# A change to a kernel

A Trainium2 kernel in raw Bass. Each change is traced through the code before it is run; then its result is given, and at the end why.

## The inputs

From the reference program:

~~~python
D_MODEL = 1024
BATCH = 1
SEQ = 512
DEPTH = 1
D_FF = 2816
ROPE_THETA = 10000.0
NORM_EPS = 1e-6
Q_BLOCK = 128
H_A = 8
Q_LORA = 384
KV_LORA = 256
D_NOPE = 64
D_ROPE_A = 32
D_V_A = 64
H_IDX = 8
D_IDX = 32
TOPK_MAX = 256
DIL_PAIRS = ((128, 1), (512, 4), (2048, 16))
N_GROUPS_B = 3
H_B = 4
D_HEAD_B = 64
N_MOD = 9
COLS = (Q_LORA, KV_LORA, D_ROPE_A, D_IDX, H_IDX, 3 * N_GROUPS_B * H_B * D_HEAD_B, 2 * D_MODEL)
D_IN = sum(COLS)
WIDTH_A = H_A * D_V_A
WIDTH_B = H_B * D_HEAD_B
D_MIX = D_MODEL
EPS = 1e-6
MLA_HEADS = 8
MLA_QK_NOPE = 64
MLA_QK_ROPE = 32
MLA_QK_DIM = MLA_QK_NOPE + MLA_QK_ROPE
MLA_V_DIM = 64
MLA_Q_RANK = 256
MLA_KV_RANK = 128
MLA_WIDTH = MLA_HEADS * MLA_V_DIM
ATTN_BLOCK = 128
RET_HEADS = 8
RET_HEAD_DIM = 64
RET_WIDTH = RET_HEADS * RET_HEAD_DIM
RET_CHUNK = 128
IN_SPLITS = (
    MLA_Q_RANK,
    MLA_KV_RANK,
    MLA_QK_ROPE,
    RET_WIDTH, RET_WIDTH, RET_WIDTH, RET_WIDTH,
)
IN_COLS = sum(IN_SPLITS)
PEER_HEADS = 8
PEER_N_KEYS = 128
def setup_inputs(seed=0):
    out = dict(first_inputs(seed))
    for name, value in second_inputs(seed + 1).items():
        if name != "x":
            out[name + "_2"] = value
    return out
def setup_inputs(seed=0):
    import zlib
    import numpy as np
    out = dict(_drawn_inputs(seed))
    spreads = {}
    factors = {'g_pre_ffn2': 2.712,
     'g_post_ffn2': 3.287,
     'g_q_norm_2': 8.0,
     'g_kv_norm_2': 5.061,
     'g_ret_norm_2': 18.271,
     'g_final_2': 7.821,
     'g_norm2_2': 5.245}
    for name, (base, spread) in spreads.items():
        noise = np.random.default_rng([zlib.crc32(name.encode()), seed]).standard_normal(out[name].shape)
        drawn = base * np.exp(spread * noise) if base else spread * noise
        out[name] = __import__('jax').numpy.asarray(drawn.astype(out[name].dtype))
    for name, factor in factors.items():
        out[name] = (out[name] * factor).astype(out[name].dtype)
    return out
~~~

## The kernel

This version passes the check below. Parts that the changes do not touch are left out, as marked.

~~~python
from contextlib import ExitStack
import numpy as np
import concourse.bass as bass
from concourse import mybir
F32 = mybir.dt.float32
F32R = mybir.dt.float32r
I32 = mybir.dt.int32
U32 = mybir.dt.uint32
ALU = mybir.AluOpType
ACT = mybir.ActivationFunctionType
AX = mybir.AxisListType
P = 128
S = 512
D = 1024
TT = S // P
# ... lines 16 to 24 left out
IDX = 32
# ... lines 26 to 39 left out
PH, NKEY, KH, PK = 8, 128, 128, 16
# ... lines 41 to 57 left out
        at = sum(x.shape[1] for x in parts)
# ... lines 59 to 90 left out
class Chain:
    def __init__(self, eng, sem):
        self.eng, self.sem, self.n = eng, sem, 0
    def __call__(self, ins):
        self.n += 1
        ins.then_inc(self.sem, 1)
        self.eng.wait_ge(self.sem, self.n)
def root_mean(nc, b, act, stat, n, squares, count, rooted):
    act.wait_ge(squares, count)
    nc.scalar.activation(stat, stat, ACT.Sqrt, scale=1.0 / n, bias=b.const("eps")).then_inc(rooted, 1)
class Bufs:
    def __init__(self, nc):
        self.nc, self.sems = nc, []
    def sem(self, name):
        self.sems.append(self.nc.alloc_semaphore(name))
        return self.sems[-1]
    def split_pair(self, own, name, chunks):
        return [own.enter_context(self.nc.sbuf_tensor(f"{name}_{part}", [P, chunks, S], F32R)) for part in ("hi", "lo")]
# ... lines 109 to 115 left out
    for _ in range(n):
# ... lines 117 to 121 left out
class WeightStream:
    def __init__(self, nc, b, own, tag, raw):
        self.nc, self.raw = nc, raw
        self.first = None
        self.hi = own.enter_context(nc.sbuf_tensor(f"{tag}_w_hi", [P, 2, SLOT], F32R))
        self.lo = own.enter_context(nc.sbuf_tensor(f"{tag}_w_lo", [P, 2, SLOT], F32R))
# ... lines 128 to 131 left out
    def load(self, sp, n, j, srcs, first=False):
        if not first:
            sp.wait_ge(self.lo_done, n - 1)
        for at, k, src in srcs:
# ... lines 136 to 169 left out
            def _(sp):
                sp.dma_start(pos_i[0:TT, :], d["positions"].rearrange("a (i p) -> (a i) p", p=P)).then_inc(pos_in, 16)
                sp.dma_start(pos_i[TT:2 * TT, :],
                             d["positions_2"].rearrange("a (i p) -> (a i) p", p=P)).then_inc(pos_in, 16)
                sp.dma_start(b.consts[:, :], d["const_pack"][:, 0:CONSTS["keys"][0]]).then_inc(const_in, 16)
                prefetch(sp, range(0, 1))
                sp.wait_ge(vec_in, 16 * n_vec_dma)
                prefetch(sp, range(1, EARLY_SLOTS))
# ... lines 178 to 240 left out
def add_chunk(nc, b, dve, w, acc, c_at, part, before, terms=DC):
# ... lines 242 to 251 left out
        ins = mm(nc, ps[:, bass.ds(col + q, 1)], acc[:, q * P:(q + 1) * P], b.const("ones")[:, 0:1], True, True)
# ... lines 253 to 259 left out
    src, at = (d["w_mod"], n) if n < EARLY_1 else (d["w_ada_2"], n - EARLY_1)
    rows = src.rearrange("a (k p) n -> p (a k) n", p=P)
# ... lines 262 to 272 left out
        chain = b.sem("mod_chain")
        with nc.Block() as block:
            @block.sync
            def _(sp):
                sp.dma_start(b.x[:, :, :], d["x"].rearrange("a (i p) n -> p (a i) n", p=P)).then_inc(x_in, 16)
                for n in range(NSLOT, N):
                    sp.wait_ge(summed, n - NSLOT + 1)
                    load_early(sp, d, w, w_in, n)
                sp.wait_ge(x_in, 16)
# ... lines 282 to 310 left out
        self.rows = [d[name].rearrange("a (k p) n -> p (a k) n", p=P) for name in ("w_mod", "w_ada_2")]
# ... lines 312 to 318 left out
    def load(self, sp, block, c, j, at, first=False):
# ... lines 320 to 323 left out
    def add(self, dve, block, c, j, pair, first=False):
# ... lines 325 to 335 left out
        for block, lo, hi, at in ((0, 0, LATE_1, EARLY_1 * MOD_COLS),
                                  (1, LATE_1, LATE_1 + LATE_2, NMOD1 + EARLY_2 * MOD_COLS)):
# ... lines 338 to 347 left out
        chain = b.sem("gates_chain")
# ... lines 349 to 386 left out
            def _(act):
                for n in range(12):
                    act.wait_ge(row_up, n + 1)
                    nc.scalar.activation(b.rows[:, n // 2, (n % 2) * 512:(n % 2) * 512 + 512], b.ps[:, 1 + n % 2, :],
                                         ACT.Copy).then_inc(row_out, 1)
def stage_norm_turn(nc, b, tag, scale_at, shift_at, h_hi, h_lo, keep_tokens=None, prefetch=None, squared=False):
    xs = b.tok
    squares = b.sem(f"{tag}_squares")
    rooted = b.sem(f"{tag}_rooted")
    rstd = b.sem(f"{tag}_rstd")
# ... lines 397 to 405 left out
            def _(sp):
                for n in range(2):
                    load(sp, n)
# ... lines 409 to 447 left out
        def _(pool):
            for k in range(0, DC, 2):
                pool.wait_ge(hi_done, k + 1)
                nc.gpsimd.tensor_tensor(h_lo[:, k, :], b.feat[:, k, :], h_hi[:, k, :], ALU.subtract)
# ... lines 452 to 471 left out
        def _(act):
            for src, hi, _lo in chunks:
                nc.scalar.activation(hi, src, ACT.Copy).then_inc(hi_done, 1)
        @block.vector
        def _(dve):
            for n, (src, hi, lo) in enumerate(chunks):
                dve.wait_ge(hi_done, n + 1)
                nc.vector.tensor_tensor(lo, src, hi, ALU.subtract)
def stage_post_norm(nc, b, tag, row):
    squares = b.sem(f"{tag}_squares")
    rooted = b.sem(f"{tag}_rooted")
    rstd = b.sem(f"{tag}_rstd")
    gated = b.sem(f"{tag}_gated")
    added = [b.sem(f"{tag}_added_by_{name}") for name in ("gpsimd", "vector")]
    ON_POOL = 2
    stat = b.post_stat[:, :]
# ... lines 488 to 491 left out
        def _(act):
            for i in range(TT):
                nc.scalar.activation(scratch(i), b.tok[:, i, :], ACT.Square,
                                     accum_out=b.post_stat[:, i:i + 1]).then_inc(squares, 1)
            root_mean(nc, b, act, stat, D, squares, TT, rooted)
            for i in range(TT):
                act.wait_ge(added[i >= ON_POOL], i % ON_POOL + 1)
                nc.scalar.activation(scratch(i), b.x[:, i, :], ACT.Square, accum_out=b.stat[:, i:i + 1])
# ... lines 500 to 511 left out
        def _(pool):
            for i in range(ON_POOL):
                pool.wait_ge(gated, i + 1)
                nc.gpsimd.tensor_tensor(b.x[:, i, :], b.x[:, i, :], b.tok[:, i, :], ALU.add).then_inc(added[0], 1)
def gate_up_slot(ws, sp, n, j, wg, wu, at, first=False):
# ... lines 517 to 535 left out
        y_up = b.sem(f"{tag}_y_up")
# ... lines 537 to 713 left out
            def _(sp):
                for n, (src, nk, _l, _s) in enumerate(jobs):
                    if n >= slots:
                        sp.wait_ge(up, (n - slots + 1) * TT)
                    width = src.shape[-1]
                    sp.dma_start(w[:, n % slots, 0:nk, 0:width],
                                 src.rearrange("(k p) n -> p k n", p=P)).then_inc(w_in[n % slots], 16)
# ... lines 721 to 734 left out
            def _(act):
                for n, (src, _n, _l, stores) in enumerate(jobs):
                    for i in acts:
                        act.wait_ge(up, n * TT + i + 1)
                        for dst, ps in stores(i, b.ps[:, (n % 2) * TT + i, 0:src.shape[-1]]):
                            ins = nc.scalar.activation(dst, ps, ACT.Copy)
                        ins.then_inc(out_act, 1)
# ... lines 742 to 792 left out
            def _(sp):
                for m in range(first, n_slots):
                    job_slot(ws, sp, jobs, m)
            @block.scalar
            def _(act):
                for m in range(n_slots + 2):
                    if first <= m < n_slots:
                        ws.round(act, m, m % 2, 16 * (m // 2 + 1), HALF * width[m // 2], m < 2)
                    if m >= 2 and m % 2 == 0 and add_row is None:
                        evacuate(act, m // 2 - 1, (0, 2), lambda dst, ps: nc.scalar.activation(dst, ps, ACT.Copy), out_act)
# ... lines 803 to 814 left out
                def _(pool):
                    for n in range(len(jobs)):
                        at = slice(n * 512, (n + 1) * 512)
                        for i in range(TT):
                            pool.wait_ge(out_dve, n * TT + i + 1)
                            nc.gpsimd.tensor_tensor(b.x[:, i, at], b.x[:, i, at], b.tok[:, i, at], ALU.add)
# ... lines 821 to 837 left out
def stage_turn(nc, b, tag, jobs):
    NB = 8
# ... lines 840 to 842 left out
    with nc.Block() as block:
        @block.tensor
        def _(pe):
            ident = b.const("identity")
            for n, (src, f, _d, _s) in enumerate(jobs):
                if n >= NB:
                    pe.wait_ge(out_act if n % 2 == 0 else out_dve, (n - NB) // 2 + 1)
                for i in range(TT):
                    ins = nc.tensor.transpose(b.ps[0:f, n % NB, i * P:(i + 1) * P], src(i), ident)
                ins.then_inc(turned, 1)
        @block.scalar
        def _(act):
            for n, (_src, f, dst, scale) in enumerate(jobs):
                if n % 2 == 0:
                    act.wait_ge(turned, n + 1)
                    nc.scalar.activation(dst, b.ps[0:f, n % NB, :], ACT.Copy,
                                         scale=1.0 if scale is None else scale).then_inc(out_act, 1)
# ... lines 860 to 869 left out
def stage_norm_rope(nc, b, tag, norms, ropes, copies=(), decays=()):
    with ExitStack() as own:
        size = 768
        tmp = own.enter_context(nc.sbuf_tensor(f"{tag}_tmp", [P, 4, size], F32))
        stat = own.enter_context(nc.sbuf_tensor(f"{tag}_stat", [P, max(1, len(norms)), TT], F32))
        squares = b.sem(f"{tag}_squares")
        chain = b.sem(f"{tag}_chain")
# ... lines 877 to 879 left out
        rooted = b.sem(f"{tag}_rooted")
# ... lines 881 to 883 left out
        with nc.Block() as block:
            @block.scalar
            def _(act):
                for n, (t, w) in enumerate(norms):
                    for i in range(TT):
                        nc.scalar.activation(b.tok[:, i, n * 512:n * 512 + w], t(i), ACT.Square,
                                             accum_out=stat[:, n, i:i + 1]).then_inc(squares, 1)
                for n, (t, w) in enumerate(norms):
                    root_mean(nc, b, act, stat[:, n, :], w, squares, TT * len(norms), rooted)
# ... lines 893 to 916 left out
            def _(pool):
                for n, (x1, x2, cos, sin) in enumerate(ropes):
                    nc.gpsimd.tensor_tensor(view(3, x1), x1, sin, ALU.mult).then_inc(second, 1)
                    pool.wait_ge(first, n + 1)
                    pool.wait_ge(second, n + 1)
                    nc.gpsimd.tensor_tensor(x2, view(2, x1), view(3, x1), ALU.add).then_inc(done, 1)
                    pool.wait_ge(done, n + 1)
def stage_attention(nc, b, tag, items, width, scale, beside=None):
    N = len(items)
    with ExitStack() as own:
# ... lines 927 to 930 left out
        total = own.enter_context(nc.sbuf_tensor(f"{tag}_total", [P, N], F32))
        inverse = own.enter_context(nc.sbuf_tensor(f"{tag}_inverse", [P, N], F32))
# ... lines 933 to 946 left out
        with nc.Block() as block:
# ... lines 948 to 981 left out
            def _(dve):
                for n in range(N + 1):
                    if n < N:
                        _p, bias, w, _v, _d = items[n]
# ... lines 986 to 1003 left out
            def _(act):
                for n in range(N + 2):
                    if n < N:
# ... lines 1007 to 1010 left out
                        nc.scalar.activation(prob[:, n % 2, 0:w], neg[:, n % 2, 0:w], ACT.Exp, bias=neg_max[:, n:n + 1],
                                             scale=-1.0, accum_out=total[:, n:n + 1]).then_inc(exp_done, 1)
# ... lines 1013 to 1020 left out
                    if m >= 0:
                        act.wait_ge(value_up, m + 1)
                        act.wait_ge(inverted, m + 1)
                        nc.scalar.activation(items[m][4], value_ps(m), ACT.Copy,
                                             scale=inverse[:, m:m + 1]).then_inc(value_out, 1)
def stage_index_scores(nc, b, q_idx_t, k_idx_t, w_idx, score, bias):
    FILL = -1e37
    items = [(i, h) for i in range(1, TT) for h in range(HEADS)]
    with ExitStack() as own:
# ... lines 1030 to 1032 left out
        added = b.sem("idx_added")
        with nc.Block() as block:
            @block.tensor
            def _(pe):
                for n, (i, h) in enumerate(items):
                    if n >= 4:
                        pe.wait_ge(relu_done, n - 3)
                    at = 32 * (h % 4)
                    mm(nc, b.ps[:, n % 4, 0:(i + 1) * P], q_idx_t[at:at + 32, h // 4, i * P:(i + 1) * P],
                       k_idx_t[at:at + 32, 0:(i + 1) * P], True, True).then_inc(up, 1)
            @block.scalar
            def _(act):
                for n, (i, h) in enumerate(items):
                    act.wait_ge(up, n + 1)
                    if n >= 2:
                        act.wait_ge(added, n - 1)
                    nc.scalar.activation(relu[:, n % 2, 0:(i + 1) * P], b.ps[:, n % 4, 0:(i + 1) * P], ACT.Relu,
                                         scale=IDX ** -0.5).then_inc(relu_done, 1)
# ... lines 1051 to 1070 left out
        self.nc, self.score, self.bias = nc, score, bias
        self.best = own.enter_context(nc.sbuf_tensor("idx_best", [P, 2, 8], F32))
        self.sem = b.sem("select_chain")
        self.link = None
# ... lines 1075 to 1077 left out
        self.link = self.link or Chain(dve, self.sem)
# ... lines 1079 to 1088 left out
def stage_gated_up(nc, b, d, h, o_a, o_b, z):
# ... lines 1090 to 1093 left out
    with ExitStack() as own:
# ... lines 1095 to 1102 left out
        with nc.Block() as block:
            @block.sync
            def _(sp):
                for m in range(DC):
                    ws.load(sp, 2 * m, 0, [(g * DC * P, DC, w_in_v[:, :, C_GATE + g * D + m * P:C_GATE + g * D + (m + 1) * P])
                                           for g in range(2)], m == 0)
                    ws.load(sp, 2 * m + 1, 1, [(0, KA, up_a[:, :, m * P:(m + 1) * P]),
                                               (KA * P, KB, up_b[:, :, m * P:(m + 1) * P])], m == 0)
# ... lines 1111 to 1161 left out
            def _(pool):
                for m in range(DC):
                    z_m = part[:, m % 2, 0, :]
                    pool.wait_ge(read, 2 * (m + 1))
                    nc.gpsimd.tensor_tensor(z_m, z_m, part[:, m % 2, 1, :], ALU.add).then_inc(z_sum, 1)
# ... lines 1167 to 1169 left out
def stage_retention(nc, b, q_t, k_t, v, y):
    with ExitStack() as own:
# ... lines 1172 to 1174 left out
        y_up = b.sem("ret_y_up")
        y_out = b.sem("ret_y_out")
        mask = b.const("decay_mask")
        with nc.Block() as block:
            @block.tensor
            def _(pe):
# ... lines 1181 to 1189 left out
                def sums(h):
# ... lines 1191 to 1198 left out
                    ins.then_inc(y_up, 1)
# ... lines 1200 to 1205 left out
            def _(dve):
                for h in range(HEADS):
                    if h >= 2:
                        dve.wait_ge(y_up, h - 1)
# ... lines 1210 to 1215 left out
            def _(act):
                for h in range(HEADS):
                    act.wait_ge(y_up, h + 1)
                    nc.scalar.activation(y[:, :, h * DH:(h + 1) * DH],
                                         b.ps[:, 4 + h % 2, 0:TT * DH].rearrange("p (i c) -> p i c", c=DH),
                                         ACT.Copy).then_inc(y_out, 1)
def stage_retention_norm(nc, b, y, gate):
    with ExitStack() as own:
# ... lines 1224 to 1226 left out
        chain = b.sem("ret_norm_chain")
        silu_done = b.sem("ret_silu")
        squares = b.sem("ret_squares")
        rooted = b.sem("ret_rooted")
# ... lines 1231 to 1234 left out
        with nc.Block() as block:
            @block.scalar
            def _(act):
                nc.scalar.activation(gate, gate, ACT.Silu).then_inc(silu_done, 1)
                root_mean(nc, b, act, mean[:, :], DH, squares, 1, rooted)
            @block.vector
            def _(dve):
# ... lines 1242 to 1246 left out
                link(nc.vector.tensor_reduce(var[:, :].rearrange("p (i h) -> p i h", h=HEADS), s3, AX.X, ALU.add))
                nc.vector.tensor_copy(mean[:, :], var[:, :]).then_inc(squares, 1)
                dve.wait_ge(rooted, 1)
                link(nc.vector.reciprocal(mean[:, :], mean[:, :]))
# ... lines 1251 to 1257 stand in the diff
    TD = ND * P
    OWN = TT - 1
    NB = NKEY
    BATCH = 4
    PER_TILE = P // BATCH
    BATCHES = ND * PER_TILE
# ... lines 1264 to 1266 left out
    HOTS = 4
    QUAD = 4
# ... lines 1269 to 1278 stand in the diff
    BESIDE = (4, 4, 2)
    whole_at = [max(n for n, (tile, _q) in enumerate(ORDER) if tile == i) + 1 for i in range(TT)]
# ... lines 1281 to 1284 left out
    v_blocks = d["expert_v_blocks"]
# ... lines 1286 to 1289 left out
    out_row = b.tok[:, OWN, :]
    feat = b.feat[:, :, :].rearrange("p a n -> p (a n)")
    u_raw = feat.rearrange("p (j o k c) -> p j o k c", j=2, o=2, k=DC)
    rows4 = b.rows[:, 0:4, :].rearrange("p a n -> p (a n)")
    q_ring = rows4[:, 0:4 * S].rearrange("p (j t) -> p j t", j=4)
    sub_keys = rows4[:, 4 * S:4 * S + 2 * KH].rearrange("p (g c) -> p g c", g=2)
    sub_keys_t = rows4[:, 4 * S + 2 * KH:4 * S + 4 * KH].rearrange("p (g c) -> p g c", g=2)
    gates_in = rows4[:, 0:2 * CHUNKS * QUAD * CHUNK].rearrange("p (j c q t) -> p j c q t", j=2, c=CHUNKS, q=QUAD)
# ... lines 1298 to 1304 stand in the diff
            k = min(-(-2 * NE * reached // sum(units)), 2 * NE) - n
            if n < NE:
                k = min(k, NE - n)
            if out and n == NE and NE - 1 in out[-1]:
# ... lines 1309 to 1314 left out
    dots_end = next(c for c in range(NB) if NE - 1 in steps[c])
    sums_at = dots_end + 2
    with ExitStack() as own:
        def sb(name, shape, dt=F32):
            return own.enter_context(nc.sbuf_tensor(name, shape, dt))
# ... lines 1320 to 1326 stand in the diff
        u_hi, u_lo = (sb(f"expert_u_{part}", [P, 2, DC, P], F32R) for part in ("hi", "lo"))
        w_hi, w_lo = (sb(f"expert_w_{part}", [P, 2, TD], F32R) for part in ("hi", "lo"))
        v_hi, v_lo = (sb(f"expert_v_{part}", [P, 2, D], F32R) for part in ("hi", "lo"))
        stage = [x[:, 0:NB * CHUNK].rearrange("p (k t) -> p k t", t=CHUNK)
                 for x in (rows4, b.x[:, :, :].rearrange("p a n -> p (a n)"))]
        top = sb("peer_top", [P, G, PK])
        top_i = sb("peer_top_i", [P, G, PK], U32)
# ... lines 1334 to 1363 left out
        chain = b.sem("peer_route_chain")
        routed = b.sem("peer_routed")
        x_kept = b.sem("residual_kept")
        x_back = b.sem("residual_back")
# ... lines 1368 to 1382 left out
        v_in = [b.sem(f"expert_v_in{j}") for j in range(2)]
        v_hi_done = b.sem("expert_v_hi_done")
# ... lines 1385 to 1390 left out
        y_up = b.sem("expert_y_up")
# ... lines 1392 to 1397 stand in the diff
                def load_q(p):
# ... lines 1399 to 1401 left out
                def load_u(a):
                    p = (G + a) // 2
                    sp.wait_ge(u_lo_done, 2 * p - 2)
                    sp.dma_start(u_raw[:, p % 2, :, :, :], u_blocks[a // 2]).then_inc(u_in[p % 2], 16)
                def load_v(c):
# ... lines 1407 to 1413 stand in the diff
                    sp.dma_start(gates_in[:, q % 2, :, :, :].rearrange("p c q t -> p c (q t)"),
                                 kept_gates[(KEPT // QUAD + q) % (NB // QUAD)]).then_inc(gate_in[q % 2], 16)
# ... lines 1416 to 1418 left out
                def load_dots(a):
                    v = NB + a
                    sp.wait_ge(w_lo_done, v - NS - KEPT + 1)
# ... lines 1422 to 1432 left out
                for a in range(0, AHEAD, 2):
                    for k in (a, a + 1):
                        if k < KEPT:
# ... lines 1436 to 1443 stand in the diff
                load_gates(0)
                load_gates(1)
                for k in range(NS):
                    sp.wait_ge(dots_kept[k], 16 * (KEPT // NS))
                sp.dma_start(b.x[:, :, :], kept_x).then_inc(x_back, 16)
                for c in range(NB):
                    a = AHEAD + c + 4
                    if c % 2 == 0 and a < NB:
                        load_u(a)
                    if c % 2 and c + 3 < NB:
                        load_v(c + 3)
                    if c % QUAD == QUAD - 1 and c // QUAD + 2 < NB // QUAD:
                        load_gates(c // QUAD + 2)
# ... lines 1457 to 1462 stand in the diff
                    pool.wait_ge(u_hi_done, n + 1)
                    nc.gpsimd.tensor_tensor(u_lo[:, n % 2, :, :], u_raw[:, n // 2 % 2, n % 2, :, :], u_hi[:, n % 2, :, :],
                                            ALU.subtract).then_inc(u_lo_done, 1)
                def gather(k):
                    r = k % RING
                    if k >= RING:
                        pool.wait_ge(row_used, k - RING + 1)
# ... lines 1470 to 1479 left out
                for n in range(G + FIRST):
                    u_rest(n)
                done = FIRST
                for i in range(ND):
                    for n in range(i * PER_TILE, (i + 1) * PER_TILE):
                        weigh_marks(n)
# ... lines 1486 to 1495 stand in the diff
                    for k in steps[c]:
                        if k + RING < 2 * NE:
                            gather(k + RING)
            @block.vector
            def _(dve):
                link = Chain(dve, chain)
# ... lines 1502 to 1520 left out
                def best_pairs(i, q):
# ... lines 1522 to 1528 left out
                    rows = {h: cand[:, h % HS, :, :].rearrange("p a c -> p (a c)") for h in heads}
# ... lines 1530 to 1561 left out
                    nc.vector.tensor_tensor(w3, best[:, hs, :], best_ps.to_broadcast([P, HS, PK]),
                                            ALU.subtract).then_inc(routed, 1)
                    dve.wait_ge(routed, ORDER.index((i, q)) + 1)
# ... lines 1565 to 1586 left out
                def weigh(m):
# ... lines 1588 to 1592 left out
                    else:
                        dve.wait_ge(dots_back[v % NS], 16 * ((v - NB) // NS + 1))
                    w = slots[v % NS].rearrange("p (c t) -> p c t", t=CHUNK)
                    nc.vector.tensor_tensor(w, w, gates_in[:, q % 2, :, m % QUAD, :], ALU.mult).then_inc(weighed, 1)
                def w_rest(m):
                    dve.wait_ge(w_hi_done, m + 1)
                    nc.vector.tensor_tensor(w_lo[:, m % 2, :], slots[(KEPT + m) % NS], w_hi[:, m % 2, :],
# ... lines 1600 to 1606 stand in the diff
                    dve.wait_ge(row_in[r], 16 * (k // RING + 1))
                    if k >= NE:
                        dve.wait_ge(row_used, k)
                    if k < NE:
                        ins = nc.vector.tensor_tensor_reduce(row_ring[r], row_ring[r], h2, 1.0, 0.0, ALU.mult, ALU.add,
# ... lines 1612 to 1617 left out
                    ins.then_inc(row_used, 1)
# ... lines 1619 to 1621 left out
                dve.wait_ge(keys_up, 2)
                at, listed_tiles, marked = BEFORE, 0, 0
# ... lines 1624 to 1630 stand in the diff
                            while marked < i * PER_TILE + (k + 1) * PER_TILE // part_of:
                                marks_of(marked)
                                marked += 1
                    at += BESIDE[i]
# ... lines 1635 to 1640 stand in the diff
                for m in range(NB):
                    if m + 1 < NB:
                        weigh(m + 1)
                        v_rest(m + 1)
                    if m == sums_at:
                        dve.wait_ge(own_gelu, 1)
                        dve.wait_ge(listed, TT)
                        link(nc.vector.tensor_tensor(act_w[:, :], act_w[:, :], lists[:, OWN % 2, 2, :], ALU.mult))
                    for n, k in enumerate(steps[m]):
                        own_step(k)
                        if n == 0 and m + 1 < NB:
# ... lines 1652 to 1660 stand in the diff
                    act.wait_ge(u_in[n // 2 % 2], 16 * (n // 4 + 1))
                    if n >= 2:
                        act.wait_ge(q_up, min(n - 1, G))
                        if n - 2 >= G:
                            act.wait_ge(dot_up, n - 1 - G)
                    nc.scalar.activation(u_hi[:, n % 2, :, :].rearrange("p k c -> p (k c)"),
                                         u_raw[:, n // 2 % 2, n % 2, :, :].rearrange("p k c -> p (k c)"),
                                         ACT.Copy).then_inc(u_hi_done, 1)
                def v_round(m):
# ... lines 1670 to 1676 stand in the diff
                        act.wait_ge(y_up, m - 1)
                    nc.scalar.activation(w_hi[:, m % 2, :], slots[(KEPT + m) % NS], ACT.Copy).then_inc(w_hi_done, 1)
                def gelu(a):
                    act.wait_ge(dot_up, a + 1)
                    if a >= NS + KEPT:
                        act.wait_ge(w_lo_done, a - NS - KEPT + 1)
                    elif a >= NS:
                        act.wait_ge(dots_kept[a % NS], 16 * (a // NS))
                    nc.scalar.activation(slots[a % NS], b.ps[:, 6 + a % 2, 0:TD], ACT.Gelu).then_inc(gelu_done, 1)
                def q_cols(g):
# ... lines 1687 to 1689 left out
                    nc.scalar.activation(q_ring[:, g % 4, :], b.ps[:, 6 + g % 2, :], ACT.Copy).then_inc(q_out, 1)
                def score_cols(g):
                    act.wait_ge(s_up, g + 1)
                    nc.scalar.activation(s[:, :, g, :], b.ps[:, g % 2, :].rearrange("p (i k) -> p i k", i=TT),
                                         ACT.Copy).then_inc(s_out, 1)
                def list_cols(i):
                    act.wait_ge(list_up, i + 1)
                    nc.scalar.activation(lists_t[:, i, :, :].rearrange("p a t -> p (a t)"), b.ps[:, 4, 0:3 * P],
                                         ACT.Copy).then_inc(list_out, 1)
                def exps(i):
                    act.wait_ge(routed, whole_at[i])
                    nc.scalar.activation(lists[:, i % 2, 2, :], lists[:, i % 2, 2, :], ACT.Exp).then_inc(exp_done, 1)
                def gate_cols(n):
# ... lines 1703 to 1708 left out
                    dst = stage[c % 2][:, :, q * BATCH:(q + 1) * BATCH].rearrange("p k t -> p t k")
                    nc.scalar.activation(dst, b.ps[:, gate_banks[n % 4], :].rearrange("p (t k) -> p t k", t=BATCH),
                                         ACT.Copy).then_inc(gate_out, 1)
# ... lines 1712 to 1717 left out
                nc.scalar.activation(iota_ps, b.const("iota"), ACT.Copy).then_inc(keys_up, 1)
                act.wait_ge(sub_up, 1)
                nc.scalar.activation(sub_keys_t.rearrange("p g k -> p (g k)"), b.ps[:, 5, 0:2 * P],
                                     ACT.Copy).then_inc(sub_out, 1)
                for g in range(G):
                    q_cols(g)
                    u_round(g + 2)
                    if g >= 1:
                        score_cols(g - 1)
                score_cols(G - 1)
# ... lines 1728 to 1735 stand in the diff
                done = FIRST
                for i in range(ND):
                    if i:
                        list_cols(i)
                    for n in range(i * PER_TILE, (i + 1) * PER_TILE):
                        gate_cols(n)
                        if (n + 1) % EVERY[i] == 0:
                            gelu(done)
                            u_round(G + done + 2)
                            done += 1
# ... lines 1746 to 1751 stand in the diff
                    if m and AHEAD + m + 1 < NB:
                        u_round(G + AHEAD + m + 1)
                    if m + 1 < NB:
                        v_round(m + 1)
# ... lines 1756 to 1767 stand in the diff
                def queries(g):
                    j, out = g % 2, b.ps[:, 6 + g % 2, :]
# ... lines 1770 to 1787 left out
                def dots_of(a):
                    j, out = a % 2, b.ps[:, 6 + a % 2, 0:TD]
                    if a < 2:
                        pe.wait_ge(q_out, G - 1 + a)
                    else:
                        pe.wait_ge(gelu_done, a - 1)
                    pe.wait_ge(u_hi_done, G + a + 1)
# ... lines 1795 to 1797 left out
                    pe.wait_ge(u_lo_done, G + a + 1)
# ... lines 1799 to 1801 left out
                def sums_of(m):
# ... lines 1803 to 1805 left out
                    for i in range(ND):
                        tok = slice(i * P, (i + 1) * P)
                        for half in range(2):
# ... lines 1809 to 1815 stand in the diff
                        ins = nc.tensor.transpose(b.ps[:, 4, n * P:(n + 1) * P], lists[:, i % 2, n, :], ident)
                    ins.then_inc(list_up, 1)
# ... lines 1818 to 1841 left out
                done = FIRST
                for i in range(ND):
                    if i:
                        turn_lists(i)
                    for n in range(i * PER_TILE, (i + 1) * PER_TILE):
                        gates(n)
# ... lines 1848 to 1858 stand in the diff
    jobs = []
    for at in (slice(0, 512), slice(512, D)):
# ... lines 1861 to 1901 stand in the diff
    out = []
# ... lines 1903 to 1908 left out
def mixer_one(nc, b, d):
    w_in = d["w_in"].rearrange("a k n -> (a k) n")
    HQ = GRP * HB
    with ExitStack() as mix:
# ... lines 1913 to 1916 left out
        with ExitStack() as dil:
# ... lines 1918 to 1943 left out
            with ExitStack() as att:
                qk_t = att.enter_context(nc.sbuf_tensor("dil_qk_t", [P, HQ, S], F32))
                bias = att.enter_context(nc.sbuf_tensor("dil_bias", [P, TT, S + 2 * P], F32))
                o = att.enter_context(nc.sbuf_tensor("dil_o", [P, TT, HB * DH], F32))
                bias_in = b.sem("dil_bias_in")
                with nc.Block() as block:
                    @block.sync
                    def _(sp):
                        sp.dma_start(bias[:, :, :], d["dilated_bias"].rearrange("p (r n) -> p r n", r=TT)).then_inc(bias_in, 16)
                        sp.wait_ge(bias_in, 16)
# ... lines 1954 to 1976 left out
                    def _(pe):
                        for k in range(2):
                            for r in range(TT):
                                ins = nc.tensor.transpose(b.ps[:, k, r * P:(r + 1) * P], o[:, r, k * P:(k + 1) * P],
                                                          b.const("identity"))
                            ins.then_inc(o_up, 1)
                    @block.vector
                    def _(dve):
                        for k in range(2):
                            dve.wait_ge(o_up, k + 1)
                            nc.vector.tensor_copy(ob_t[:, k, :].rearrange("p (n r) -> p r n", r=TT),
                                                  b.ps[:, k, :].rearrange("p (r n) -> p r n", r=TT))
        with ExitStack() as dsa:
# ... lines 1990 to 2035 left out
            with ExitStack() as att:
                bias = att.enter_context(nc.sbuf_tensor("dsa_bias", [P, TT, S], F32))
# ... lines 2038 to 2040 left out
                    def _(dve):
                        nc.vector.tensor_scalar(wi[:, :, :], lat[:, :, C_WI:C_WI + HEADS], float(HEADS ** -0.5), None, ALU.mult)
# ... lines 2043 to 2055 left out
def latent_attention(nc, b, tag, q_t, k_t, v, bias, o_t, beside=None):
# ... lines 2057 to 2067 left out
def mixer_two(nc, b, d):
    w_in = d["w_in_2"].rearrange("a k n -> (a k) n")
    with ExitStack() as mix:
# ... lines 2071 to 2106 left out
        with ExitStack() as mla:
# ... lines 2108 to 2145 left out
            with ExitStack() as att:
                bias = att.enter_context(nc.sbuf_tensor("mla_bias", [P, S + P], F32))
                with nc.Block() as block:
                    @block.vector
                    def _(dve):
                        nc.vector.memset(bias[:, 0:S - P], 0.0)
                        nc.vector.tensor_copy(bias[:, S - P:S], b.const("causal_bias"))
                latent_attention(nc, b, "mla", q_t, k_t, v, lambda i: bias[:, S - (i + 1) * P:S], y_t[:, 0:4, :])
# ... lines 2154 to 2164 stand in the diff
    with ExitStack() as ctx:
        def sb(name, shape, dt=F32):
            return ctx.enter_context(nc.sbuf_tensor(name, shape, dt))
        b.consts = sb("consts", [P, CONSTS["keys"][0]])
        b.x = sb("residual", [P, TT, D])
        b.tok = sb("tok", [P, TT, D])
        b.feat = sb("feat", [P, DC, S])
        b.feat_slots = b.feat[:, :, :].rearrange("p (j a) n -> p j (a n)", j=2)
        b.rows = sb("gate_rows", [P, 6, D])
# ... lines 2174 to 2179 left out
        b.stat = sb("stat", [P, TT])
        b.post_stat = sb("post_stat", [P, TT])
        b.ps = ctx.enter_context(nc.psum_tensor("ps", [P, 8, 512], F32))
        def const(name):
            at, n = CONSTS[name]
            return b.consts[:, at:at + n]
        b.const = const
# ... lines 2187 to 2198 left out
        if upto >= 3:
            b.end_of_part()
            ffn(nc, b, "ffn2", 2, 6, d["w_gate2"], d["w_up2"], d["w_down2"], 2)
        if upto >= 4:
            b.end_of_part()
# ... lines 2204 to 2212 stand in the diff
        "w_ada_2", "b_ada_2", "g_norm1_2", "w_in_2", "g_q_norm_2", "w_uq_2", "g_kv_norm_2", "w_ukv_2",
        "g_ret_norm_2", "w_out_2", "g_norm2_2", "w_query_2", "sub_keys_2", "expert_u_2", "expert_v_2",
# ... lines 2215 to 2238 left out
~~~

## The check

Each version is built for the chip and then run in the instruction-level simulator with its race detector on. The run must end, and the outputs must be finite and agree with the reference within bounds. A version can fail by a data race, a semaphore race, a deadlock, NaN or inf, wrong values, a read of memory that it has not written, or a refusal by the build. The simulator fills memory that was never written with NaN and refuses most reads of bytes that still belong to an earlier tile.

## Change 1, to the kernel above

~~~diff
--- before.py
+++ after.py
@@ -1251,7 +1251,7 @@
                 link(nc.vector.tensor_tensor(y3, y3, mean[:, :].unsqueeze(2).to_broadcast(full), ALU.mult))
                 dve.wait_ge(silu_done, 1)
                 link(nc.vector.tensor_tensor(gate, gate, y[:, :, :], ALU.mult))
-def stage_peer(nc, b, d, h):
+def stage_peer(nc, b, d, h, out):
     G = 2 * PH
     NE = PH * PK
     ND = TT - 1
@@ -1269,10 +1269,11 @@
     RING = 4
     SHARES, HS = 4, 2
     NS = 8
-    FIRST = 6
+    FIRST = 10
+    LAST = 6
     EVERY = (2, 2, 4)
-    AHEAD = FIRST + sum(PER_TILE // e for e in EVERY)
-    KEPT = 40
+    AHEAD = FIRST + sum(PER_TILE // e for e in EVERY) + LAST
+    KEPT = 48
     ORDER = ((0, 0), (1, 0), (0, 1), (0, 2), (1, 1), (0, 3), (1, 2), (1, 3), (2, 0), (2, 1),
              (2, 2), (2, 3), (3, 0), (3, 1), (3, 2), (3, 3))
     BEFORE = 6
@@ -1298,7 +1299,7 @@
     dense = b.tok[:, 0:ND, :].rearrange("p a n -> p (a n)")
     slots = [dense[:, k * TD:(k + 1) * TD] for k in range(NS)]
     def own_steps():
-        units = [2 if AHEAD + c < NB else 1 for c in range(NB - 4)] + [0] * 4
+        units = [5 if AHEAD + c < NB else 2 for c in range(NB - 6)] + [0] * 6
         out, n, reached = [], 0, 0
         for c in range(NB):
             reached += units[c]
@@ -1320,7 +1321,7 @@
         s = sb("peer_s", [P, TT, G, NKEY])
         flat_s = s[:, :, :, :].rearrange("p i g k -> p i (g k)")
         row_ring = [flat_s[:, 2 + r // 2, (r % 2) * D:(r % 2 + 1) * D] for r in range(RING)]
-        v_raw = flat_s[:, 0:2, :].rearrange("p j (o n) -> p j o n", o=2)
+        v_raw = [flat_s[:, 1 - j, :].rearrange("p (o n) -> p o n", o=2) for j in range(2)]
         more_hots = sb("peer_hots", [P, 2, 2 * BATCH * NKEY])
         hots = [flat_s[:, 0, 0:1024], flat_s[:, 0, 1024:2048], more_hots[:, 0, :], more_hots[:, 1, :]]
         hots = [x.rearrange("p (o t k) -> p o t k", o=2, t=BATCH) for x in hots]
@@ -1392,6 +1393,14 @@
         row_in = [b.sem(f"own_row_in{r}") for r in range(RING)]
         row_used = b.sem("own_row_used")
         own_gelu = b.sem("own_gelu")
+        y_whole = [b.sem(f"expert_y_whole{i}") for i in range(ND)]
+        final_chain = b.sem("final_chain")
+        added = b.sem("final_added")
+        squares = b.sem("final_squares")
+        rooted = b.sem("final_rooted")
+        ready = b.sem("final_ready")
+        stored = b.sem("final_stored")
+        dst = out.rearrange("a (i p) n -> p (a i) n", p=P)
         with nc.Block() as block:
             @block.sync
             def _(sp):
@@ -1407,7 +1416,7 @@
                     j = c // 2 % 2
                     if c >= 4:
                         sp.wait_ge(v_lo_done, c - 2)
-                    sp.dma_start(v_raw[:, j, :, :], v_blocks[(KEPT + c) % NB // 2]).then_inc(v_in[j], 16)
+                    sp.dma_start(v_raw[j], v_blocks[(KEPT + c) % NB // 2]).then_inc(v_in[j], 16)
                 def load_gates(q):
                     if q >= 2:
                         sp.wait_ge(weighed, (q - 1) * QUAD)
@@ -1436,8 +1445,9 @@
                             keep_dots(k)
                     if a + 4 < AHEAD + 4:
                         load_u(a + 4)
+                sp.wait_ge(routed, whole_at[1])
+                load_v(0)
                 sp.wait_ge(gate_up, BATCHES)
-                load_v(0)
                 load_v(2)
                 for j in range(2):
                     sp.wait_ge(gate_kept[j], 16 * (CHUNKS // 2))
@@ -1457,6 +1467,10 @@
                     if 0 <= c + NS - 1 - (NB - KEPT) < KEPT:
                         load_dots(c + NS - 1 - (NB - KEPT))
                 sp.wait_ge(x_back, 16)
+                for n, i in enumerate((OWN, 0, 1, 2)):
+                    sp.wait_ge(ready, n + 1)
+                    sp.dma_start(dst[:, i, :], b.tok[:, i, :]).then_inc(stored, 16)
+                sp.wait_ge(stored, 16 * TT)
             @block.gpsimd
             def _(pool):
                 def u_rest(n):
@@ -1486,10 +1500,12 @@
                         if (n + 1) % EVERY[i] == 0:
                             u_rest(G + done)
                             done += 1
-                u_rest(G + AHEAD)
+                for n in range(G + AHEAD - LAST, G + AHEAD):
+                    u_rest(n)
                 pool.wait_ge(routed, TT * SHARES)
                 for k in range(RING):
                     gather(k)
+                u_rest(G + AHEAD)
                 for c in range(NB):
                     if AHEAD + c + 1 < NB:
                         u_rest(G + AHEAD + c + 1)
@@ -1600,7 +1616,7 @@
                                             ALU.subtract).then_inc(w_lo_done, 1)
                 def v_rest(m):
                     dve.wait_ge(v_hi_done, m + 1)
-                    nc.vector.tensor_tensor(v_lo[:, m % 2, :], v_raw[:, m // 2 % 2, m % 2, :], v_hi[:, m % 2, :],
+                    nc.vector.tensor_tensor(v_lo[:, m % 2, :], v_raw[m // 2 % 2][:, m % 2, :], v_hi[:, m % 2, :],
                                             ALU.subtract).then_inc(v_lo_done, 1)
                 def own_step(k):
                     r = k % RING
@@ -1624,7 +1640,7 @@
                 for i in range(ND):
                     part_of = SHARES * BESIDE[i]
                     for k, _step in enumerate(route(ORDER[at:at + BESIDE[i]])):
-                        if listed_tiles <= i + 1 and whole_at[listed_tiles] <= at + k // SHARES:
+                        if listed_tiles <= i + 1 and whole_at[listed_tiles] + (listed_tiles > 0) <= at + k // SHARES:
                             shares_of_head(listed_tiles)
                             listed_tiles += 1
                         if k or i:
@@ -1635,6 +1651,12 @@
                 while listed_tiles < TT:
                     shares_of_head(listed_tiles)
                     listed_tiles += 1
+                last = Chain(dve, final_chain)
+                def store_ready(n, i):
+                    dve.wait_ge(rooted, n + 1)
+                    last(nc.vector.reciprocal(b.stat[:, i:i + 1], b.stat[:, i:i + 1]))
+                    nc.vector.scalar_tensor_tensor(b.tok[:, i, :], b.x[:, i, :], b.stat[:, i:i + 1], b.rows[:, 5, :],
+                                                   ALU.mult, ALU.mult).then_inc(ready, 1)
                 weigh(0)
                 v_rest(0)
                 w_rest(0)
@@ -1652,9 +1674,22 @@
                             w_rest(m + 1)
                     if not steps[m] and m + 1 < NB:
                         w_rest(m + 1)
+                    if m == NB - 5:
+                        dve.wait_ge(x_back, 16)
+                        dve.wait_ge(row_used, 2 * NE)
+                        last(nc.vector.tensor_tensor(out_row, out_row, b.rows[:, 4, :], ALU.mult))
+                    if m == NB - 4:
+                        nc.vector.tensor_tensor(b.x[:, OWN, :], b.x[:, OWN, :], out_row, ALU.add).then_inc(added, 1)
+                    if m == NB - 2:
+                        store_ready(0, OWN)
                 for i in range(ND):
-                    dve.wait_ge(y_up, NB)
-                    nc.vector.tensor_copy(b.tok[:, i, 512:1024], b.ps[:, 2 * i + 1, :])
+                    y = b.ps[:, 2 * i:2 * i + 2, :].rearrange("p a n -> p (a n)")
+                    dve.wait_ge(y_whole[i], 1)
+                    last(nc.vector.tensor_tensor(b.tok[:, i, :], y, b.rows[:, 4, :], ALU.mult))
+                    nc.vector.tensor_tensor(b.x[:, i, :], b.x[:, i, :], b.tok[:, i, :], ALU.add).then_inc(added, 1)
+                    if i:
+                        store_ready(i, i - 1)
+                store_ready(ND, ND - 1)
             @block.scalar
             def _(act):
                 def u_round(n):
@@ -1670,7 +1705,7 @@
                     act.wait_ge(v_in[m // 2 % 2], 16 * (m // 4 + 1))
                     if m >= 2:
                         act.wait_ge(y_up, m - 1)
-                    nc.scalar.activation(v_hi[:, m % 2, :], v_raw[:, m // 2 % 2, m % 2, :], ACT.Copy).then_inc(v_hi_done, 1)
+                    nc.scalar.activation(v_hi[:, m % 2, :], v_raw[m // 2 % 2][:, m % 2, :], ACT.Copy).then_inc(v_hi_done, 1)
                 def w_round(m):
                     act.wait_ge(weighed, m + 1)
                     if m >= 2:
@@ -1728,8 +1763,9 @@
                 act.wait_ge(keys_in, 16)
                 nc.scalar.activation(keys_ps, keys[:, :], ACT.Copy).then_inc(keys_up, 1)
                 for a in range(FIRST):
+                    if a == FIRST - 4:
+                        exps(0)
                     if a == FIRST - 2:
-                        exps(0)
                         list_cols(0)
                     gelu(a)
                     u_round(G + a + 2)
@@ -1746,6 +1782,17 @@
                         if n == i * PER_TILE + PER_TILE // 2 - 3 and i + 1 < ND:
                             exps(i + 1)
                 exps(OWN)
+                for a in range(AHEAD - LAST, AHEAD):
+                    gelu(a)
+                    if a + 2 <= AHEAD:
+                        u_round(G + a + 2)
+                def square(n, i):
+                    act.wait_ge(added, n + 1)
+                    nc.scalar.activation(feat[:, i * D:(i + 1) * D], b.x[:, i, :], ACT.Square,
+                                         accum_out=b.stat[:, i:i + 1]).then_inc(squares, 1)
+                    act.wait_ge(squares, n + 1)
+                    nc.scalar.activation(b.stat[:, i:i + 1], b.stat[:, i:i + 1], ACT.Sqrt, scale=1.0 / D,
+                                         bias=b.const("eps")).then_inc(rooted, 1)
                 v_round(0)
                 w_round(0)
                 for m in range(NB):
@@ -1756,12 +1803,13 @@
                         w_round(m + 1)
                     if AHEAD + m < NB:
                         gelu(AHEAD + m)
+                    if m == NB - 3:
+                        square(0, OWN)
                     if m == dots_end + 1:
                         act.wait_ge(row_used, NE)
                         nc.scalar.activation(act_w[:, :], dots[:, :], ACT.Gelu).then_inc(own_gelu, 1)
-                for i in range(ND):
-                    act.wait_ge(y_up, NB)
-                    nc.scalar.activation(b.tok[:, i, 0:512], b.ps[:, 2 * i, :], ACT.Copy)
+                for n in range(1, TT):
+                    square(n, n - 1)
             @block.tensor
             def _(pe):
                 ident = b.const("identity")
@@ -1809,7 +1857,10 @@
                             at = slice(half * 512, half * 512 + 512)
                             ins = split_products(nc, b.ps[:, 2 * i + half, :], (w_hi[:, j, tok], w_lo[:, j, tok]),
                                                  (v_hi[:, j, at], v_lo[:, j, at]), m == 0, m == NB - 1)
-                    ins.then_inc(y_up, 1)
+                        if m == NB - 1:
+                            ins.then_inc(y_whole[i], 1)
+                    if m < NB - 1:
+                        ins.then_inc(y_up, 1)
                 def turn_lists(i):
                     pe.wait_ge(listed, i + 1)
                     for n in range(3):
@@ -1848,11 +1899,13 @@
                         if (n + 1) % EVERY[i] == 0:
                             dots_of(done)
                             done += 1
+                for a in range(AHEAD - LAST, AHEAD):
+                    dots_of(a)
                 pe.wait_ge(gate_out, BATCHES)
                 for m in range(NB):
+                    sums_of(m)
                     if AHEAD + m < NB:
                         dots_of(AHEAD + m)
-                    sums_of(m)
 def stage_output(nc, b, tag, w_src, o, add_row=None):
     def lhsT(k, i):
         return o[0][:, k, i * P:(i + 1) * P], o[1][:, k, i * P:(i + 1) * P]
@@ -1861,41 +1914,6 @@
         jobs.append((w_src[:, at], lhsT, lambda i, ps, at=at: [(b.tok[:, i, at], ps)]))
     with ExitStack() as own:
         stage_project_split(nc, b, tag, jobs, WeightStream(nc, b, own, tag, b.feat_slots), add_row)
-def stage_final(nc, b, out):
-    added = b.sem("final_added")
-    squares = b.sem("final_squares")
-    chain = b.sem("final_chain")
-    ready = b.sem("final_ready")
-    rooted = b.sem("final_rooted")
-    rstd = b.sem("final_rstd")
-    stored = b.sem("final_stored")
-    dst = out.rearrange("a (i p) n -> p (a i) n", p=P)
-    with nc.Block() as block:
-        @block.vector
-        def _(dve):
-            link = Chain(dve, chain)
-            for i in range(TT):
-                link(nc.vector.tensor_tensor(b.tok[:, i, :], b.tok[:, i, :], b.rows[:, 4, :], ALU.mult))
-                nc.vector.tensor_tensor(b.x[:, i, :], b.x[:, i, :], b.tok[:, i, :], ALU.add).then_inc(added, 1)
-            dve.wait_ge(rooted, 1)
-            nc.vector.reciprocal(b.stat[:, :], b.stat[:, :]).then_inc(rstd, 1)
-            dve.wait_ge(rstd, 1)
-            for i in range(TT):
-                nc.vector.scalar_tensor_tensor(b.tok[:, i, :], b.x[:, i, :], b.stat[:, i:i + 1], b.rows[:, 5, :],
-                                               ALU.mult, ALU.mult).then_inc(ready, 1)
-        @block.scalar
-        def _(act):
-            for i in range(TT):
-                act.wait_ge(added, i + 1)
-                nc.scalar.activation(b.feat[:, 2 * i:2 * i + 2, :].rearrange("p a n -> p (a n)"), b.x[:, i, :],
-                                     ACT.Square, accum_out=b.stat[:, i:i + 1]).then_inc(squares, 1)
-            root_mean(nc, b, act, b.stat[:, :], D, squares, TT, rooted)
-        @block.sync
-        def _(sp):
-            for i in range(TT):
-                sp.wait_ge(ready, i + 1)
-                sp.dma_start(dst[:, i, :], b.tok[:, i, :]).then_inc(stored, 16)
-            sp.wait_ge(stored, 16 * TT)
 def cols3(t, i, c0, heads, width):
     return t[:, i, c0:c0 + heads * width].rearrange("p (h c) -> p h c", c=width)
 def rope_items(b, t, heads, width, at, half, table, pos):
@@ -2154,11 +2172,11 @@
         y = b.split_pair(mix, "y", DC)
         stage_split(nc, b, "y_split", [(y_t, *y)])
         stage_output(nc, b, "o2", d["w_out_2"].rearrange("a k n -> (a k) n"), y, add_row=3)
-def peer(nc, b, d):
+def peer(nc, b, d, out):
     with ExitStack() as own:
         h = b.split_pair(own, "query_h", DC)
         stage_norm_turn(nc, b, "nt5", 4, 12, *h, keep_tokens=b.tok[:, TT - 1, :])
-        stage_peer(nc, b, d, h)
+        stage_peer(nc, b, d, h, out)
 def build_program(nc, d, out, upto=99):
     b = Bufs(nc)
     b.n_freq = ROPE_A // 2 + DH // 2
@@ -2204,9 +2222,7 @@
             mixer_two(nc, b, d)
         if upto >= 5:
             b.end_of_part()
-            peer(nc, b, d)
-        if upto >= 5:
-            stage_final(nc, b, out)
+            peer(nc, b, d, out)
 _INS = ["x", "c", "positions", "w_mod", "b_mod", "g_pre_ffn1", "w_gate1", "w_up1", "w_down1", "g_post_ffn1",
         "g_pre_mix", "w_in", "g_cq", "g_ckv", "w_uq", "w_uk", "w_uv", "w_iq", "w_up_a", "w_up_b", "w_o",
         "g_post_mix", "g_pre_ffn2", "w_gate2", "w_up2", "w_down2", "g_post_ffn2", "c_2", "positions_2",
~~~

### Trace

1. Inventory of the diff, in order.
 - `stage_peer` takes `out`.
 - FIRST 6 to 10, new LAST=6, AHEAD 46 to 56, KEPT 40 to 48.
 - `own_steps` weights become 5/2/0.
 - `v_raw` becomes a list: entry 0 in tile 1 of `flat_s`, entry 1 in tile 0.
 - New semaphores: `y_whole`, `final_chain`, `added`, `squares`, `rooted`, `ready`, `stored`.
 - SP: `load_v(0)` moves to after a `routed` wait; output stores are added.
 - Pool: six more `u_rest`, and `u_rest(G + AHEAD)` moves behind the gathers.
 - DVE: indexing of `v_raw`, a list condition, `store_ready`, the final norm.
 - ACT: `exps(0)` moves, a LAST loop and `square` are added.
 - PE: `y_whole`, a LAST loop, and `sums_of` before `dots_of`.
 - `stage_final` is removed; `peer` passes `out`.

2. Constants. G=16, NB=128, PER_TILE=32, BATCHES=96. The sum over EVERY is 16+16+8=40, so AHEAD=10+40+6=56. KEPT=48 is a multiple of NS=8 and of QUAD=4. Is the slot ring still whole? `gelu(a)` for a=8..55 waits `dots_kept[a % NS]` at 16*(a//8), at most 96; each of the eight semaphores gets 48/8=6 increments, or 96. `gelu(56)` waits `w_lo_done` 1, and `w_rest(0)` reads slot 48%8=0, the slot that it overwrites. `load_dots(0)` comes at c=73 with v=128 and waits `w_lo_done` 73; the last user of slot 0 is m=72. The ring closes.

3. List condition on DVE. whole_at = 6, 8, 12, 16. Can the later listing stall ACT against DVE? Tile 1 is listed where 9 <= 6 + k//4, at k=12; by then 24 marks are issued. ACT runs `exps(1)` after gate 13, needing 14 marks and `routed` 8, both present. Tile 2 needs 13 <= 10 + k//4, again k=12, with 32+24 marks against the 46 needed. Tile 3 would need 17 and falls to the `while`. No cycle shows here. `exps(0)` at a=6 needs `routed` 6, which comes from DVE's first six shares.

4. `v_raw`. Entry 0 overlays scores of tile 1. SP waits `routed` 8, reached after share (1,3); earlier score reads precede that increment on DVE, though their chaining is in lines left out. Entry 1 overlays tile 0, where `hots` 0 and 1 also live; its load follows `gate_up` 96, after all gate products. Rows 2 and 3 hold `row_ring`, disjoint.

5. U pipeline, SP side. `load_u(a)` waits `u_lo_done` 2p-2 = G+a-2. The prelude ends at a=54 with `load_u(58)`, waiting 72, so `u_rest(71)` = `u_rest(G+55)` must have run. Pool issues `range(G + AHEAD - LAST, G + AHEAD)` = 66..71 before the gathers, so that wait can be met. The main loop loads 60+c for even c below 68. Every block has a load.

6. U pipeline, Pool side. Calls cover 0..25 (`G + FIRST`), 26..65 in the batch loop, 66..71, then 72 (`G + AHEAD`), then G+AHEAD+c+1 = 73..143. All 144 indices appear, each with `pool.wait_ge(u_hi_done, n + 1)`. The last one needs `u_hi_done` 144.

7. U pipeline, ACT side: do the `u_round` calls also cover 144 indices?
 - The query loop calls `u_round(g + 2)`, g=0..15, ending at 17 = G+1. Rounds 0 and 1 would be in lines left out, as passing code needs.
 - FIRST loop: `u_round(G + a + 2)`, a=0..9, G+2..G+11.
 - Batch loop: done=10..49, G+12..G+51.
 - LAST loop: a=50..55 under `if a + 2 <= AHEAD`. a=50 gives G+52, a=54 gives G+56, and a=55 has 57 <= 56 false, so nothing.
 - Main loop: `if m and AHEAD + m + 1 < NB: u_round(G + AHEAD + m + 1)`. m=0 is excluded, m=1 gives G+58, and the last is m=70, giving G+127.
 Index G+57 = 73 is called nowhere.

8. Could an unseen or altered line supply it? The old batch loop ended at done=45, calling G+47 = G+AHEAD+1, which is why the main loop could skip m=0. The four lines 1752 to 1755 are printed, and the two ACT hunks have offsets 1746 to 1782 (plus 11 lines) and 1756 to 1803, a difference of 47 = 36+11. Nothing else changed between them, and the code from `exps(OWN)` to the loop is in the hunk. The gap is real.

9. Follow the counts. After G+56, `u_hi_done` = 73. On PE `dots_of(56)` needs 73: met. ACT at m=1 runs `u_round(G+58)`, waiting `dot_up` 57, met, and count 74 results. Pool's `u_rest(73)` then passes on 74 and subtracts the old `u_hi[:, 1]` (block 55) from raw block 57; `dots_of(57)` likewise uses that old high part. The values are finite and the bytes were written. In general ACT iteration m leaves the count at 73+m, exactly what `dots_of(56+m)` and `u_rest(72+m)` need, so the middle of the loop keeps moving: at m=30, count 103 against dots 86 needing 16+87=103.

10. Does this shift create an unordered access before the end? `u_rest(n)` beyond 73 now starts after round n+1 instead of round n, a stronger wait. Round n+1 writes the other `u_hi` half from the one that rest n reads; round n+2 waits for the dots of block n-G, which wait `u_lo_done` n+1. `load_u` waits on rests that themselves follow the relevant rounds. No race opens in these buffers.

11. The last trip. The last round at m=70 makes 143. At m=71 ACT has no `u_round` and reaches `gelu(127)`, which waits `dot_up` 128. PE in `dots_of(127)` waits `u_hi_done` G+127+1 = 144. Pool in `u_rest(143)` also waits 144. Only ACT increments it, and no call remains. PE therefore never reaches `sums_of(72)`, `y_up` stays at 72, and SP never sees `ready`.

12. Remaining places. PE order: `sums_of(m)` first needs `v_round(m)`, `w_round(m)` and their rests; for m=0 they come before ACT's `gelu(56)`, so no earlier stall. `sums_of` uses banks 0..5 and dots use 6, 7. `own_steps` has weights 5 for c<72, 2 for 72..121 and 0 after, total 460. The tail stores each `b.tok` row after `ready`, and `square` writes `feat` behind the last U reads; both start from m=123 and are not reached. `y_whole[i]` has one increment and its own wait.

13. Weighing. The missing round 73 would spoil dot 57, yet that result cannot reach an output, since three engines end in waits on a count one above the total. This holds on every schedule. No race, refusal or unwritten read was found ahead of it. The forecast is a run that stops at `dots_of(127)` with `u_hi_done` stuck at 143.

Verdict before the run: it deadlocks (chance of passing: 4 in 100).

### Result

The version deadlocked.

~~~text
DeadlockException: Deadlock detected!
simulate(): machine quiescent with 41 timeline(s) still parked — deadlock:
  core 0 I-12473: parked on SemWait { wait: SyncWait { sync_type: semaphore, id: 156, ant_name: Some("expert_v_lo_done"), wait_mode: sem_ge_imm, wait_value: Some(74), wait_reg: None }, receive_overhead_ns: 0 }
  core 0 I-13928: parked on SemWait { wait: SyncWait { sync_type: semaphore, id: 151, ant_name: Some("expert_u_hi_done"), wait_mode: sem_ge_imm, wait_value: Some(144), wait_reg: None }, receive_overhead_ns: 35 }
  core 0 I-16429: parked on SemWait { wait: SyncWait { sync_type: semaphore, id: 166, ant_name: Some("own_row_in3"), wait_mode: sem_ge_imm, wait_value: Some(800), wait_reg: None }, receive_overhead_ns: 11 }
  core 0 I-18703: parked on SemWait { wait: SyncWait { sync_type: semaphore, id: 157, ant_name: Some("expert_dot_up"), wait_mode: sem_ge_imm, wait_value: Some(128), wait_reg: None }, receive_overhead_ns: 4 }
  core 0 I-25133: parked on SemWait { wait: SyncWait { sync_type: semaphore, id: 151, ant_name: Some("expert_u_hi_done"), wait_mode: sem_ge_imm, wait_value: Some(144), wait_reg: None }, receive_overhead_ns: 29 }
[cut]
~~~

## Trying a fix

Steps 7 to 11 found this. The printed waits for `expert_u_hi_done` 144 and `expert_dot_up` 128 are their final stall; round G+57 is skipped by `if m and AHEAD + m + 1 < NB:`. A repair must issue that round once, before the later rounds.

~~~diff
--- before.py
+++ after.py
@@ -1797,5 +1797,5 @@
                 w_round(0)
                 for m in range(NB):
-                    if m and AHEAD + m + 1 < NB:
+                    if AHEAD + m + 1 < NB:
                         u_round(G + AHEAD + m + 1)
                     if m + 1 < NB:
~~~

The calls now cover rounds 0 to 143 once each. Round 73 waits for `dot_up` 56, already reached by `gelu(55)`, and those dots follow `u_rest(71)`, so the old high half is free. Its raw pair comes from `load_u(56)`, already issued in the prelude. The risk is the tail from m=123 onwards, which the run above did not reach: square scratch, chained scaling, output stores. Its counts and orders agree on the printed lines, so a pass is likely. Chance of passing: 88 in 100.

The patched version passed the check.

The pass confirms that the one missing round was the fault, and that the tail from m=123 runs in the simulator; the patched version was not run on a chip. The patch cures it: all 144 rounds are issued and no part of the change is given up. By the same counts, calling `u_round(G + a + 2)` unconditionally in the `LAST` loop would mend it too, issuing the round before `v_round(0)`.

## Why change 1 failed

A wait for at least 144 is met only if 144 increments are issued. The Trainium skill on debugging hangs names an unsatisfiable semaphore wait as a cause, so the unrepaired version would hang a chip too (not run). Before the change, the batch loop ended at done=45 and itself issued G+`AHEAD`+1, so skipping m=0 lost nothing.

The trace in hindsight. The forecast was right. Step 7 decided it, and step 11 followed the count to 143 against 144. Step 12 is false in "both start from m=123": m=`NB - 5`=123 only multiplies `out_row`, while `square(0, OWN)` stands at `NB - 3`=125 and `store_ready(0, OWN)` at `NB - 2`=126. Step 13's three engines are those of step 11: PE and Pool wait for `expert_u_hi_done` 144, ACT for `expert_dot_up` 128. The other two printed waits, `own_row_in3` 800 on DVE and `expert_v_lo_done` 74 on SP, follow from the stalls of Pool and ACT. Step 4 left the chaining of the score reads to omitted lines, and step 7 took rounds 0 and 1 from them. The patched version settles the doubts on list order, the `v_raw` overlay and the slot ring for the simulator only.

To carry over. When the bounds or guards of a pipelined prelude or its main loop change, list every index that each loop passes to the producing call, and compare the total of increments with the largest wait. A main loop that skips m=0 relies on the prelude to have issued that index.
